# A change to a kernel

A Trainium2 kernel in raw Bass. Each change is traced through the code before it is run; then its result is given, and at the end why.

## The inputs

From the reference program:

~~~python
D_MODEL = 1024
BATCH = 1
SEQ = 512
DEPTH = 2
N_ATTN_HEADS = 4
QK_NOPE_DIM = 128
QK_ROPE_DIM = 64
QK_HEAD_DIM = QK_NOPE_DIM + QK_ROPE_DIM
V_HEAD_DIM = 128
Q_RANK = 256
KV_RANK = 128
ATTN_WIDTH = N_ATTN_HEADS * V_HEAD_DIM
ROPE_THETA = 10000.0
Q_BLOCK = 128
CONV_CH = 512
CONV_WIDTH = 31
CONV_PAD = CONV_WIDTH // 2
D_MIX = ATTN_WIDTH + CONV_CH
IN_WIDTH = Q_RANK + KV_RANK + QK_ROPE_DIM + 2 * CONV_CH
N_EXPERTS = 16
CAPACITY_FACTOR = 2
EXPERT_FF = 1024
N_MOD = 6
EPS = 1e-6
DEPTH_2 = 1
N_MEM = 256
CHUNK = 128
A_GROUPS = 8
A_WIDTH = 1024
A_GROUP_DIM = A_WIDTH // A_GROUPS
B_HEADS = 10
B_WIDTH = 1280
B_HEAD_DIM = B_WIDTH // B_HEADS
CONV_WIDTH_2 = 4
LRU_C = 8.0
C_HEADS = 4
C_HEAD_DIM = 256
C_WIDTH = C_HEADS * C_HEAD_DIM
N_BRANCH = 3
IN_WIDTH_2 = 2 * A_WIDTH + 2 * B_WIDTH + C_WIDTH + N_BRANCH * D_MODEL
SPLIT_POINTS = (A_WIDTH, 2 * A_WIDTH, 2 * A_WIDTH + B_WIDTH, 2 * A_WIDTH + 2 * B_WIDTH,
                2 * A_WIDTH + 2 * B_WIDTH + C_WIDTH)
def setup_inputs(seed=0):
    out = dict(first_inputs(seed))
    for name, value in second_inputs(seed + 1).items():
        if name != "x":
            out[name + "_2"] = value
    return out
def setup_inputs(seed=0):
    import zlib
    import numpy as np
    out = dict(_drawn_inputs(seed))
    spreads = {}
    factors = {'q_latent_g': 8.0,
     'kv_latent_g': 3.834,
     'q_head_g': 7.658,
     'k_head_g': 7.41,
     'conv_b': 5.205,
     'conv_norm_b': 8.0}
    for name, (base, spread) in spreads.items():
        noise = np.random.default_rng([zlib.crc32(name.encode()), seed]).standard_normal(out[name].shape)
        drawn = base * np.exp(spread * noise) if base else spread * noise
        out[name] = __import__('jax').numpy.asarray(drawn.astype(out[name].dtype))
    for name, factor in factors.items():
        out[name] = (out[name] * factor).astype(out[name].dtype)
    return out
~~~

## The kernel

This version passes the check below. Parts that the changes do not touch are left out, as marked.

~~~python
import math
from contextlib import ExitStack
import concourse.bass as bass
from concourse import mybir
F32 = mybir.dt.float32
I32 = mybir.dt.int32
ALU = mybir.AluOpType
ACT = mybir.ActivationFunctionType
AX_X = mybir.AxisListType.X
P = 128
D = 1024
KT = D // P
S = 512
# ... lines 14 to 20 left out
CT = CONV_CH // P
PAD = TAPS // 2
YW = S + 2 * PAD
EXPERTS, CAP = 16, 64
PAIRS = EXPERTS // 2
IN_ORDER = (0, 1, 2, 3, 4, 5, 8, 9, 10, 11, 6, 7)
# ... lines 27 to 115 left out
def load_mixer(sp, A, M, ahead):
    src = A["w_kv_2"][0].rearrange("(k p) n -> p k n", p=P)
    for i in range(SLOTS):
        sp.dma_start(first_mixer_chunk(M, i), src[:, :, 2 * P * i:2 * P * (i + 1)]).then_inc(ahead["slot_in"][i], 16)
# ... lines 120 to 126 left out
    for name in ("b_o_2", "ln_in_g_2", "ln_in_b_2", "ln_mem_g_2", "ln_mem_b_2", "ln1_g_2", "ln1_b_2", "ln2_g_2", "ln2_b_2"):
        src = A[name] if len(A[name].shape) == 1 else A[name].rearrange("a d -> (a d)")
        sp.dma_start(rows2[row:row + KT, :], src.rearrange("(k p) -> k p", p=P)).then_inc(ahead["rows_in2"], 16)
        row += KT
def prologue(nc, A, sem, M):
# ... lines 132 to 146 left out
    with nc.Block() as block:
# ... lines 148 to 190 left out
        def _(dve):
# ... lines 192 to 202 left out
            step(dve.tensor_scalar(turns, turns, ROUND, None, ALU.subtract))
            for part in (TWO_PI_A, TWO_PI_B, TWO_PI_C):
                step.settle()
                step(dve.scalar_tensor_tensor(ang, turns, -part, ang, ALU.mult, ALU.add))
# ... lines 207 to 220 left out
def layer(nc, A, sem, M, l, ahead):
# ... lines 222 to 329 left out
    with nc.Block() as block:
# ... lines 331 to 397 left out
        def _(pool):
# ... lines 399 to 405 left out
            def outputs_rest(n, first):
# ... lines 407 to 409 left out
                pool.tensor_tensor(ye_lo, ye, ye_hi.bitcast(F32), ALU.subtract).then_inc(ye_lo_ready, 1)
# ... lines 411 to 413 left out
            with pool.If(l > DEPTH - 2):
                pool.wait_ge(kv_split, 1)
                pool.tensor_tensor(kv_low, h_tok[:, 0:SLOT], kv_high.bitcast(F32), ALU.subtract)
                for kt in range(KT):
                    pool.wait_ge(memT_split, kt + 1)
                    pool.tensor_tensor(memT_low[:, kt, :], memT[:, kt, :], memT_high[:, kt, :].bitcast(F32), ALU.subtract)
# ... lines 420 to 781 left out
        def _(act):
# ... lines 783 to 788 left out
            def w_in_split_tile(at_tile):
                i, high = IN_ORDER[at_tile], w_in_high[at_tile % 3]
# ... lines 791 to 794 left out
                if i < IN_TILES - 1:
                    act.activation(high, w_in[i], ACT.Copy).then_inc(w_in_split, 1)
                else:
                    act.activation(high.rearrange("p k (a n) -> p k a n", a=2),
# ... lines 799 to 831 left out
            for i in range(10):
                act.wait_ge(qk_mm, i + 1)
                src = ps[:, i % 6, :]
                if i < 6 and i % 3 < 2:
                    h = 2 * (i // 3) + i % 3
                    act.activation(sqs[:, h, :], src, ACT.Square)
                    act.activation(qn[:, h, :], src, ACT.Identity, scale=vec[:, QHG:QHG + 1]).then_inc(qk_ev, 1)
                elif i < 6:
                    act.activation(sqs[:, 4 + i // 3, :], src, ACT.Square)
                    act.activation(qr[:, i // 3, :], src, ACT.Identity, scale=vec[:, QRG:QRG + 1]).then_inc(qk_ev, 1)
                else:
                    act.activation(sqs[:, i, :], src, ACT.Square)
                    act.activation(kn[:, i - 6, :], src, ACT.Identity, scale=vec[:, KHG:KHG + 1]).then_inc(qk_ev, 1)
# ... lines 845 to 954 left out
        def _(dve):
# ... lines 956 to 974 left out
            def convolve():
                last = [0] * CT
                for n, (c, t) in enumerate(tap_order()):
                    w, src = convw[:, t * CT + c:t * CT + c + 1], ypad[:, c, t:t + S]
                    if t == 0:
                        dve.wait_ge(dve_proj, c + 1)
                        op = dve.tensor_scalar(acc[:, c, :], src, w, vec[:, CB + c:CB + c + 1], ALU.mult, ALU.add)
                    else:
                        dve.wait_ge(conv_tap, last[c])
                        op = dve.scalar_tensor_tensor(acc[:, c, :], src, w, acc[:, c, :], ALU.mult, ALU.add)
# ... lines 985 to 987 left out
            def w_in_rest(at_tile):
# ... lines 989 to 993 left out
                high = w_in_high[at_tile % 3].bitcast(F32)
                if i < IN_TILES - 1:
                    dve.tensor_tensor(w_in_low[i], w_in[i], high, ALU.subtract).then_inc(w_in_ready, 1)
                else:
                    dve.wait_ge(proj, IN_ORDER.index(2 * CT) + 1)
                    dve.tensor_tensor(w_in_low[2 * CT].rearrange("p k (a n) -> p k a n", a=2), w_in[i].unsqueeze(2).to_broadcast([P, KT, 2, ROPE]),
                                      high.rearrange("p k (a n) -> p k a n", a=2), ALU.subtract).then_inc(w_in_ready, 1)
            for i in range(2):
                w_in_rest(i)
            for kt in range(KT):
                dve.wait_ge(h_split, kt + 1)
                dve.tensor_tensor(h_low[:, kt, :], hT[:, kt, :], h_high[:, kt, :].bitcast(F32), ALU.subtract).then_inc(h_low_ready, 1)
# ... lines 1006 to 1064 left out
            def mix_rest(n):
# ... lines 1066 to 1069 left out
                dve.tensor_tensor(mix_low[:, kt, :], mix[:, kt, :], mix_high[:, kt, :].bitcast(F32), ALU.subtract).then_inc(mix_ready, 1)
            for i in range(4 * HEADS + 1):
# ... lines 1072 to 1092 left out
                if 7 <= i < 7 + KT:
                    kt = i - 7
                    dve.wait_ge(w_out_split, kt + 1)
                    dve.tensor_tensor(w_out_low[:, kt, :], w_out[:, kt, :], w_out_high[kt].bitcast(F32), ALU.subtract).then_inc(w_out_ready, 1)
# ... lines 1097 to 1128 left out
            dve.tensor_tensor(lg[:], lg[:], mx[:, 0:TT].unsqueeze(2).to_broadcast([P, TT, EXPERTS]), ALU.subtract).then_inc(r_sub, 1)
# ... lines 1130 to 1136 left out
            for n in range(CAP // 8):
                src = work if n else ps[0:EXPERTS, 6, :]
                step.settle()
                step(dve.max(top8[:], src))
                step.settle()
                step(dve.match_replace(work, top8[:], src, -1.0))
# ... lines 1143 to 1189 left out
            with dve.If(l > DEPTH - 2):
# ... lines 1191 to 1201 left out
                for t in range(MT):
                    dve.tensor_scalar(mem_tok[:, t], mem_tok[:, t], mem_mv[:, 2 * t:2 * t + 1], mem_rstd[:, t:t + 1], ALU.subtract, ALU.mult).then_inc(mem_norm, 1)
            pair_of_experts(PAIRS - 1, False, True)
            add_pair(PAIRS - 1)
def memory(nc, ctx):
# ... lines 1207 to 1209 left out
    for name, shape in dict(xT=[P, KT, S], const=[P, C_ALL], ones=[P, P]).items():
        M[name] = ctx.enter_context(nc.sbuf_tensor(name, shape, F32))
    return M
def memory1(nc, ctx, M):
    M = dict(M)
    shared = dict(hy=[P, 2 * KT * S], h_tok=[P, TT * D], one_hot_T=[P, EXPERTS * S], ring=[P, 6 * TT * D])
    with ExitStack() as rounded:
        halves = dict(ring=[P, 3 * TT * D], ring2=[P, 3 * TT * D])
        for name, shape in {**shared, **halves}.items():
            M[name + "_r"] = rounded.enter_context(nc.sbuf_tensor(name + "_r", shape, FR))
    for name, shape in dict(
# ... lines 1221 to 1225 left out
    ).items():
        M[name] = ctx.enter_context(nc.sbuf_tensor(name, shape, F32))
# ... lines 1228 to 1240 left out
SLOTS, SLOT = 4, KT * 2 * P
# ... lines 1242 to 1249 left out
def second(nc, A, sem, M, ahead_of):
# ... lines 1251 to 1287 left out
    w_split, w_ready, x_split, x_ready, u_split, u_low_ready, ob_split, ob_low_ready, y_split, y_low_ready, x_whole = (
        sem(n) for n in ("w_split", "w_ready", "x_split", "x_ready", "u_split", "u_low_ready", "ob_split", "ob_low_ready", "y_split", "y_low_ready", "x_whole"))
# ... lines 1290 to 1309 left out
    def chunk(src, used, count):
        chunks.append(src)
        last_use.append((used, count))
    CH_H, CH_V, CH_U, CH_K = {}, {}, {}, {}
    for h in range(B_HEADS):
        if h < 2:
            for n in (range(KV_BEFORE), range(KV_BEFORE, 8))[h]:
                CH_K[n] = len(chunks)
                chunk(cols("w_kv_2", 2 * P * n), kv_mm, 2 * n + 2)
        CH_H[h] = len(chunks)
        chunk(two("w_in_2", Z_X, B_W, h * P), bz_mm, 2 * h + 2)
        if h in V_SLOTS:
            n = V_SLOTS.index(h)
            CH_V[n] = len(chunks)
            chunk(cols("w_in_2", Z_V + 2 * P * n), v_mm, TT * (n + 1))
        if h in U_SLOTS:
            n = U_SLOTS.index(h)
            CH_U[n] = len(chunks)
            chunk(cols("w_in_2", Z_U + 2 * P * n), u_mm, 2 * n + 2)
    CH_MA = len(chunks)
    for n in range(4):
        chunk(cols("w_in_2", Z_M + 2 * P * n), mz_mm, 2 * n + 2)
        chunk(cols("p_a_2", 2 * P * n), m_mm, 2 * n + 2)
    CH_MB = len(chunks)
    for n in range(4):
        chunk(cols("w_in_2", Z_M + D + 2 * P * n), mz_mm, KT + 2 * n + 2)
        for dt in (2 * n, 2 * n + 1):
            chunk(cols("p_b_2", P * dt, P), m_mm, KT + dt + 1)
    CH_Q = len(chunks)
    for n in range(4):
        chunk(cols("w_in_2", Z_Q + 2 * P * n), q_mm, 2 * n + 2)
    CH_ZC = len(chunks)
    for n in range(4):
        chunk(cols("w_in_2", Z_M + 2 * D + 2 * P * n), mz_mm, 2 * KT + 2 * n + 2)
    CH_PC = len(chunks)
    for n in range(4):
        chunk(cols("p_c_2", 2 * P * n), m_mm, 2 * KT + 2 * n + 2)
    CH_O = len(chunks)
    for n in range(4):
        chunk(cols("w_o_2", 2 * P * n), wo_mm, 2 * n + 2)
    CH_E = len(chunks)
    def slot_of(tensors, i):
        src = chunks[i]
        k, n = src.shape[1], math.prod(src.shape[2:])
        return tensors[i % SLOTS][:, 0:k * n].rearrange("p (k n) -> p k n", k=k)
    def high_of(i):
        if i > 0:
            return slot_of(w_high, i)
        return ahead_of["halves"][0].rearrange("p (k n) -> p k n", k=KT)
    def low_half(i):
        if i > 0:
            return slot_of(w_low, i)
        return ahead_of["halves"][1].rearrange("p (k n) -> p k n", k=KT)
    def landed_chunk(i):
        return ahead_of["chunk"][i] if i < SLOTS else slot_of(raw, i)
    sizes = [16 * (2 if len(src.shape) == 4 else 1) for src in chunks]
    def landed(i):
        return sum(sizes[i % SLOTS:i + 1:SLOTS])
    with nc.Block() as block:
        @block.sync
        def _(sp):
            for a in range(GROUPS_A // 2):
                sp.dma_start(w_s[:, a], A["w_s_2"][0, 2 * a:2 * a + 2].rearrange("g t s -> t g s")).then_inc(ws_in, 16)
            sp.dma_start(w_a, A["w_a_2"][0].rearrange("h i j -> i h j")).then_inc(wab_in, 16)
            sp.dma_start(w_x, A["w_x_2"][0].rearrange("h i j -> i h j")).then_inc(wab_in, 16)
            for i, src in enumerate(chunks):
                if i < SLOTS:
                    continue
                if i == CH_ZC:
                    sp.wait_ge(m_mm, 2 * KT)
                    sp.wait_ge(kv_out, 16)
                    sp.dma_start(v[:], A["mem_kv"]).then_inc(kv_back, 16)
                sp.wait_ge(*last_use[i - SLOTS])
                dst = slot_of(raw, i)
                if len(src.shape) == 3:
                    sp.dma_start(dst, src).then_inc(slot_in[i % SLOTS], 16)
                else:
                    for a in range(2):
                        sp.dma_start(dst[:, :, a * P:(a + 1) * P], src[:, :, a, :]).then_inc(slot_in[i % SLOTS], 16)
                if i == CH_K[7] + SLOTS:
                    sp.wait_ge(kv_ready, 16)
                    sp.dma_start(A["mem_kv"], kv_whole).then_inc(kv_out, 16)
        @block.gpsimd
        def _(pool):
            for i in range(2):
                zero = pool.memset(xpad[i][:, 0:TAPS_B - 1], 0.0)
# ... lines 1396 to 1402 stand in the diff
                low(i, slot_of(w_low, i), landed_chunk(i), slot_of(w_high, i))
            pool.wait_ge(kv_mm, 16)
            for dst, src in ((bv_row, A["b_in_2"][:, Z_V:Z_V + A_W]), (lvg_row, A["ln_v_g_2"]), (lvb_row, A["ln_v_b_2"]),
                             (bs_row, A["b_s_2"].rearrange("a g t -> a (g t)"))):
                pool.dma_start(dst, src.to_broadcast([P, D])).then_inc(bc_in, 16)
            pool.wait_ge(ws_kept, 2)
            pool.affine_select(out=wT[:], in_=wT[:], compare_op=ALU.is_ge, fill=0.0, base=0, pattern=[[0, GROUPS_A], [1, P]], channel_multiplier=-1).then_inc(wT_ready, 1)
            pool.wait_ge(w_ready, CH_MA - 1)
            for i in range(CH_MA, CH_E):
                low(i, slot_of(w_low, i), landed_chunk(i), slot_of(w_high, i))
        @block.tensor
        def _(pe):
            def passes(out, terms, ready=None):
                for n, (s_high, s_low, m_high, m_low) in enumerate(terms):
                    if ready is not None:
                        pe.wait_ge(ready[0], ready[1] + (n + 1))
                    pe.matmul(out, s_high, m_high, start=(n == 0), stop=False)
                    pe.matmul(out, s_high, m_low, start=False, stop=False)
                    mm = pe.matmul(out, s_low, m_high, start=False, stop=(n == len(terms) - 1))
                return mm
            def feature_tile(bank, i, n, high, low, ready=None):
                pe.wait_ge(w_ready, i)
                h, l, tile = slot_of(w_high, i), slot_of(w_low, i), slice(n * P, (n + 1) * P)
                return passes(ps[:, bank, :], [(h[:, k, tile], l[:, k, tile], high[k], low[k]) for k in range(chunks[i].shape[1])], ready)
            def tiles(x):
                return [x[:, k, :] for k in range(x.shape[1])]
            def z_tile(bank, i, n, ready=None):
                return feature_tile(bank, i, n, tiles(x_high), tiles(x_low), ready)
            def turn_vectors():
                pe.wait_ge(rows_in2, 16 * 15)
                pe.transpose(ps[:, 6, 0:NV1], rows1[0:NV1, :], ident[0:NV1, 0:NV1]).then_inc(rows_turned, 1)
                pe.transpose(ps[:, 7, 0:NV2 - NV1], rows2[0:NV2 - NV1, :], ident[0:NV2 - NV1, 0:NV2 - NV1]).then_inc(rows_turned, 1)
            def norm_sum(x, kt):
                return pe.matmul(ps[:, 0, :], ones[:], x[:, kt, :], start=(kt == 0), stop=(kt == KT - 1))
            def kv_tile(i):
                if i >= 4:
                    pe.wait_ge(kv_ready, i - 3 if i < 2 * KV_BEFORE else i - 1)
                bank = 2 + i % 4 if i < 2 * KV_BEFORE else 4 + i % 2
                c = CH_K[i // 2]
                if c >= 1:
                    pe.wait_ge(w_ready, c)
                h, l, half = high_of(c), low_half(c), slice((i % 2) * P, (i % 2 + 1) * P)
                if i < KT:
                    mm = passes(ps[:, bank, 0:MEM], [(h[:, k, half], l[:, k, half], memT_high[:, k, :], memT_low[:, k, :]) for k in range(KT)])
                else:
                    mm = passes(ps[:, bank, 0:2 * P], [(memT_high[:, k, half], memT_low[:, k, half], h[:, k, :], l[:, k, :]) for k in range(KT)])
                mm.then_inc(kv_mm, 1)
            pe.wait_ge(mean_kept, 1)
            for g in range(TT):
                first = ident[:, GROUP * g:GROUP * g + 1].to_broadcast([P, P])
                mm = pe.matmul(ps[:, 0, g * P:(g + 1) * P], first, tmp[:, 5, 0:P], start=True, stop=True)
            mm.then_inc(mean_bc, 1)
            turn_vectors()
            for i in range(3):
                kv_tile(i)
            for kt in range(KT):
                pe.wait_ge(l_sq, kt + 1)
                for g in range(TT):
                    mm = pe.matmul(ps[GROUP * g:GROUP * (g + 1), 1, 0:P], ones[:, 0:GROUP], x_sq[:, kt, g * P:(g + 1) * P], start=(kt == 0), stop=(kt == KT - 1))
            mm.then_inc(l_ss, 1)
            kv_tile(3)
            pe.wait_ge(l_inv, 1)
            pe.wait_ge(l_dev, KT)
            for g in range(TT):
                first = ident[:, GROUP * g:GROUP * g + 1].to_broadcast([P, P])
                mm = pe.matmul(ps[:, 0, g * P:(g + 1) * P], first, tmp[:, 4, 0:P], start=True, stop=True)
            mm.then_inc(l_bc, 1)
            for i in range(4, 2 * KV_BEFORE):
                kv_tile(i)
            pe.wait_ge(vec2_ready, 2)
            def head_tile(h, part):
                i = 2 * h + part
                if i < 4:
                    pe.wait_ge(kv_ready, 16)
                else:
                    pe.wait_ge(bz_ev, i - 3)
                z_tile(2 + i % 4, CH_H[h], part).then_inc(bz_mm, 1)
            def first_head():
                pe.wait_ge(kv_ready, 2 * KV_BEFORE - 2)
                pe.wait_ge(w_ready, CH_H[0])
                high, low = slot_of(w_high, CH_H[0]), slot_of(w_low, CH_H[0])
                for k in range(KT):
                    pe.wait_ge(x_ready, k + 1)
                    for part in range(2):
                        tile = slice(part * P, (part + 1) * P)
                        pe.matmul(ps[:, 2 + part, :], high[:, k, tile], x_high[:, k, :], start=(k == 0), stop=False)
                        pe.matmul(ps[:, 2 + part, :], high[:, k, tile], x_low[:, k, :], start=False, stop=False)
                        mm = pe.matmul(ps[:, 2 + part, :], low[:, k, tile], x_high[:, k, :], start=False, stop=(k == KT - 1))
# ... lines 1491 to 1498 left out
            def v_tiles(n):
                pe.wait_ge(w_ready, CH_V[n])
# ... lines 1501 to 1506 left out
            def u_tiles(n):
                for part in range(2):
                    i = 2 * n + part
# ... lines 1510 to 1513 left out
                    z_tile(i % 2, CH_U[n], part).then_inc(u_mm, 1)
# ... lines 1515 to 1633 left out
        def _(act):
# ... lines 1635 to 1706 left out
            for h in range(B_HEADS):
# ... lines 1708 to 1738 left out
                if h - 1 in V_SLOTS:
                    n = V_SLOTS.index(h - 1)
                    for t in range(TT):
                        act.wait_ge(v_biased, TT * n + t + 1)
                        part = v3[:, t, n * 2 * P:(n + 1) * 2 * P]
                        act.activation(part, part, ACT.Gelu_apprx_tanh).then_inc(v_gelu, 1)
# ... lines 1745 to 1758 left out
            def merge_gate(n, src):
                if n >= 2:
                    act.wait_ge(m_y, n - 1)
                act.activation(gate_sg[n % 2], src, ACT.Sigmoid, bias=col(V_BIN + Z_M // P + n)).then_inc(m_sg, 1)
# ... lines 1763 to 1827 left out
        def _(dve):
# ... lines 1829 to 1842 left out
            def low_of(n):
                dve.wait_ge(w_split, n)
                dve.tensor_tensor(slot_of(w_low, n), landed_chunk(n), slot_of(w_high, n).bitcast(F32), ALU.subtract).then_inc(w_ready, 1)
            dve.tensor_scalar(tmp[:, 5, 0:P], ps[:, X_SUM, 0:P], 1.0 / D, None, ALU.mult).then_inc(mean_kept, 1)
            dve.wait_ge(mean_bc, 1)
            for kt in range(KT):
                dve.tensor_tensor(xT[:, kt, :], xT[:, kt, :], ps[:, 0, :], ALU.subtract).then_inc(l_dev, 1)
# ... lines 1850 to 1853 left out
            for n in range(KT + 3):
# ... lines 1855 to 1860 left out
                dve.tensor_tensor(x_low[:, kt, :], xT[:, kt, :], x_high[:, kt, :].bitcast(F32), ALU.subtract).then_inc(x_ready, 1)
# ... lines 1862 to 1889 left out
            def head_conv(h):
# ... lines 1891 to 1893 left out
                x, src = xc[h % 2], xpad[h % 2]
                for t in range(TAPS_B):
                    w = col(V_CW + t * B_HEADS + h)
                    if t == 0:
                        step(dve.tensor_scalar(x, src[:, 0:S], w, col(V_CB + h), ALU.mult, ALU.add))
                    else:
                        step.settle()
                        op = dve.scalar_tensor_tensor(x, src[:, t:t + S], w, x, ALU.mult, ALU.add)
# ... lines 1902 to 1925 left out
            def v_norm(t):
                step(dve.scalar_tensor_tensor(v3[:, t], v3[:, t], small[:, 8 + 2 * t:9 + 2 * t], lvg_row, ALU.subtract, ALU.mult))
# ... lines 1928 to 1937 left out
            def u_rest(k):
                dve.wait_ge(u_split, k + 1)
                dve.tensor_tensor(u_low[:, k, :], u[:, k, :], act_high[:, k, :].bitcast(F32), ALU.subtract).then_inc(u_low_ready, 1)
            dve.wait_ge(w_ready, KV_BEFORE - 1)
# ... lines 1942 to 1996 left out
            def merge(branch):
                for dt in range(KT):
# ... lines 1999 to 2002 left out
                    if branch == 0:
                        dve.tensor_tensor(y[:, dt, :], sg, out, ALU.mult).then_inc(m_y, 1)
                        if dt >= 3:
                            for h in (2 * (dt - 3), 2 * (dt - 3) + 1):
                                dve.wait_ge(ob_split, h + 1)
                                dve.tensor_tensor(ob_low[:, h, :], ob[:, h, :], ob_high[h].bitcast(F32), ALU.subtract).then_inc(ob_low_ready, 1)
# ... lines 2009 to 2014 left out
            def whole_rest(kt):
                dve.wait_ge(y_split, kt + 1)
                dve.tensor_tensor(y_low[:, kt, :], y[:, kt, :], y_high[:, kt, :].bitcast(F32), ALU.subtract).then_inc(y_low_ready, 1)
            merge(0)
            merge(1)
            def oc_rest(h):
                dve.wait_ge(oc_ready, h + 1)
                for k in (2 * h, 2 * h + 1):
                    dve.tensor_tensor(u_low[:, k, :], u[:, k, :], act_high[:, k, :].bitcast(F32), ALU.subtract).then_inc(u_low_ready, 1)
# ... lines 2024 to 2054 left out
RING = 7
# ... lines 2056 to 2070 left out
def sparse(nc, A, sem, M):
# ... lines 2072 to 2075 left out
    raw, low, high = ([M[name][:, i * SLOT:(i + 1) * SLOT] for i in range(RING)] for name in ("ring3", "ring3_r", "ring3_high"))
# ... lines 2077 to 2108 left out
    chunk_used, w_split, w_ready = sem("chunk_used3"), sem("w_split3"), sem("w_ready3")
# ... lines 2110 to 2124 left out
    with nc.Block() as block:
        @block.sync
        def _(sp):
# ... lines 2128 to 2135 left out
            for q, (kind, n) in enumerate(order):
# ... lines 2137 to 2142 left out
                if kind == "down":
                    src = A["w_down_2"][0, expert].rearrange("e (k p) n -> p (e k) n", p=P)
                    sp.dma_start(down_view(raw, n), src).then_inc(slot_in[q % RING], 16)
                else:
                    k0 = 0 if kind == "up0" else 4
                    src = A["w_up_2"][0, expert].rearrange("e (k p) n -> p (e k) n", p=P)
                    sp.dma_start(up_view(raw, kind, n), src[:, k0:k0 + 4]).then_inc(slot_in[q % RING], 16)
# ... lines 2150 to 2180 left out
        def _(pe):
# ... lines 2182 to 2241 left out
            def up(n, half):
                i, kind = n // PER_GROUP, f"up{half}"
                pe.wait_ge(w_ready, split_no[kind, n])
# ... lines 2245 to 2248 left out
                h, l = up_view(high, kind, n), up_view(low, kind, n)
# ... lines 2250 to 2263 left out
            def down(n):
# ... lines 2265 to 2268 left out
                if is_split("down", n):
                    pe.wait_ge(w_ready, split_no["down", n])
                    pe.wait_ge(hidT_low, sum(is_split("down", m) for m in range(n + 1)))
                    h, l = down_view(high, n), down_view(low, n)
# ... lines 2273 to 2297 left out
        def _(act):
# ... lines 2299 to 2327 left out
            def split(kind, n):
                act.wait_ge(*landed(kind, n))
                q = place[kind, n] % RING
                act.activation(high[q], raw[q], ACT.Copy).then_inc(w_split, 1)
# ... lines 2332 to 2363 left out
        def _(dve):
# ... lines 2365 to 2389 left out
            dve.tensor_tensor(ex, gl[:, :, 0:4], wide(top), ALU.subtract).then_inc(g_sub, 1)
# ... lines 2391 to 2396 left out
            dve.tensor_tensor(inner, inner, wide(top), ALU.subtract).then_inc(e_sub, 1)
# ... lines 2398 to 2407 left out
            op(dve.tensor_tensor(toff, tend, tiles, ALU.subtract))
# ... lines 2409 to 2437 left out
            def split_rest(kind, n):
# ... lines 2439 to 2441 left out
                dve.tensor_tensor(low[q], raw[q], high[q].bitcast(F32), ALU.subtract).then_inc(w_ready, 1)
            def tokens_rest(i):
                for half in range(2):
                    dve.wait_ge(xh_ready, 2 * i + half + 1)
                    ks = slice(4 * half, 4 * half + 4)
                    dve.tensor_tensor(xl[i % 2][:, ks, :], ps[:, 6 + half, :].rearrange("p (k n) -> p k n", k=4), xh[i % 2][:, ks, :].bitcast(F32), ALU.subtract).then_inc(xl_ready, 1)
# ... lines 2448 to 2461 left out
            def finish_y(i):
# ... lines 2463 to 2465 left out
                op(dve.scalar_tensor_tensor(yt[i % 2], yt[i % 2], V["mv"][:, 0:1], gain_row, ALU.subtract, ALU.mult))
# ... lines 2467 to 2476 left out
            for n in range(UNITS + 2):
# ... lines 2478 to 2489 left out
                if 1 <= n <= UNITS and is_split("down", n - 1):
                    dve.wait_ge(hidT_ready, n)
                    dve.tensor_tensor(hTl[(n - 1) % 2], ps[:, 4 + (n - 1) % 2, 0:2 * P].rearrange("p (k n) -> p k n", k=2), hTh[(n - 1) % 2].bitcast(F32), ALU.subtract).then_inc(hidT_low, 1)
# ... lines 2493 to 2499 left out
def memory3(nc, ctx, M):
    M = dict(M)
    shared = dict(ring3=[P, RING * SLOT])
    with ExitStack() as rounded:
        for name, shape in shared.items():
            M[name + "_r"] = rounded.enter_context(nc.sbuf_tensor(name + "_r", shape, FR))
    for name, shape in shared.items():
        M[name] = ctx.enter_context(nc.sbuf_tensor(name, shape, F32))
    for name, shape in dict(ring3_high=[P, RING * SLOT], xg_high=[P, 2, KT, P], xg_low=[P, 2, KT, P], hidT_high=[P, 2, 2, P], hidT_low=[P, 2, 2, P]).items():
        M[name] = ctx.enter_context(nc.sbuf_tensor(name, shape, FR))
    for name, shape in dict(xtok=[P, TT, D], route=[P, sum(ROUTE.values())], w_r2=[P, KT, GROUP], xg=[P, 2, D], yt=[P, 2, D], sg3=[P, 2, FF2],
                            hid3=[P, 2, FF2], hidT=[P, 2, 2, P], rows3=[P, 2 * D]).items():
        M[name] = ctx.enter_context(nc.sbuf_tensor(name, shape, F32))
    M["route_i"] = ctx.enter_context(nc.sbuf_tensor("route_i", [P, 3 * TILES], I32))
    return M
def memory2(nc, ctx, M):
    M = dict(M)
    shared = dict(u=[P, KT, S], y=[P, KT, S], raw=[P, SLOTS * SLOT], wT=[P, GROUPS_A, P], ob=[P, B_HEADS, S], v=[P, TT * D], tmp=[P, 8 * S + 2 * (S + TAPS_B - 1)])
    with ExitStack() as rounded:
        for name, shape in shared.items():
            M[name + "_r"] = rounded.enter_context(nc.sbuf_tensor(name + "_r", shape, FR))
    for name, shape in shared.items():
        M[name] = ctx.enter_context(nc.sbuf_tensor(name, shape, F32))
    for name, shape in dict(w_high=[P, SLOTS * SLOT], x_high=[P, KT, S], act_high=[P, KT, S]).items():
        M[name] = ctx.enter_context(nc.sbuf_tensor(name, shape, FR))
    for name, shape in dict(lru=[P, 6, B_HEADS], small=[P, 112], vec2=[P, NV2]).items():
        M[name] = ctx.enter_context(nc.sbuf_tensor(name, shape, F32))
# ... lines 2527 to 2554 left out
def constants():
    import numpy as np
    c = np.zeros((P, C_ALL), np.float32)
    part = np.arange(P)
# ... lines 2559 to 2563 left out
    c[:, C_SLOT:C_SLOT + P] = part % CAP + 1
    c[:, C_PSLOT] = part % CAP + 1
    freq = np.float32(1.0) / np.float32(10000.0) ** (np.arange(0, ROPE, 2, dtype=np.float32) / np.float32(ROPE))
    c[:, C_PAIR + GROUP // 2:C_PAIR + GROUP] = 1.0
    c[:, C_FREQ] = freq[part % half]
    c[:, C_EPS6], c[:, C_EPS5] = EPS, 1e-5
    return c
def kernel(**inputs):
# ... lines 2572 to 2577 left out
    for name, value in [*inputs.items(), ("const", constants())]:
        a = _np.ascontiguousarray(value)
        arrays[f"in_{name}"] = a
        A[name] = nc.dram_tensor(f"in_{name}", a.shape, _mybir.dt.from_np(a.dtype), kind="ExternalInput").ap()
# ... lines 2582 to 2587 left out
~~~

## The check

Each version is built for the chip and then run in the instruction-level simulator with its race detector on. The run must end, and the outputs must be finite and agree with the reference within bounds. A version can fail by a data race, a semaphore race, a deadlock, NaN or inf, wrong values, a read of memory that it has not written, or a refusal by the build. The simulator fills memory that was never written with NaN and refuses most reads of bytes that still belong to an earlier tile.

## Change 1, to the kernel above

~~~diff
--- before.py
+++ after.py
@@ -1396,7 +1396,9 @@
             zero.then_inc(pads_zero, 1)
             def low(i, dst, src, high):
                 pool.wait_ge(w_split, i)
-                pool.tensor_tensor(dst, src, high.bitcast(F32), ALU.subtract).then_inc(w_ready, 1)
+                for a in range(0, KT, 2):
+                    part = pool.tensor_tensor(dst[:, a:a + 2], src[:, a:a + 2], high[:, a:a + 2].bitcast(F32), ALU.subtract)
+                part.then_inc(w_ready, 1)
             for i in range(1, KV_BEFORE):
                 if i >= 2:
                     pool.wait_ge(w_ready, i - 1)
~~~

### Trace

1. There is one hunk, inside Pool's `low(i, dst, src, high)`. One `tensor_tensor` subtract over the whole chunk becomes four, over `a` = 0, 2, 4, 6, each on `[:, a:a + 2]` of dim 1 of `dst`, `src` and `high`. `w_ready` is incremented once, by the fourth. The buffers touched are the `w_low`, `w_high` and raw slots (or the ahead chunk for i < 4). Every Pool call of `low` is affected.

2. Semaphore counts: `part.then_inc(w_ready, 1)` stands after the loop, so each chunk still adds exactly 1. The waits `pe.wait_ge(w_ready, i)` and `pool.wait_ge(w_ready, CH_MA - 1)` keep their values. No deadlock comes from the count.

3. Does the fourth instruction's increment cover the three before it? The Trainium skill's GPSIMD page says that each Q7 core starts instruction N+1 when it has finished its share of N, and that an instruction completes only when all eight cores have signalled done, with write data landed. A core serves the same 16 partitions in each of the four, and the slices are disjoint in the free dimension. None reads what another core wrote. When the fourth completes, each core has finished the earlier three, so the increment covers them.

4. Operand legality: `dst[:, a:a + 2]` of a `[P, k, n]` view gives `[P, 2, n]`, unit step in n, partitions from dim 0. The operands are in SBUF, with the same dtypes as before. `KT` is D // P = 8 and is in scope. This is legal on Pool.

5. Does `range(0, KT, 2)` cover dim 1 of every chunk? `slot_of` takes `k, n = src.shape[1], math.prod(src.shape[2:])`, so k follows the source and is not fixed at 8. Early calls, `for i in range(1, KV_BEFORE)`, take "w_kv_2" chunks: 1024 rows, k = 8, n = 256. Slices 0:2, 2:4, 4:6, 6:8 cover all of it.

6. The later calls are `for i in range(CH_MA, CH_E)`. Counting chunks before it: 8 of kv, 10 of heads, and 4 each of V and U (A_WIDTH / 256, as `Z_V + 2 * P * n` steps) give CH_MA = 26. Then come 8 chunks of w_in and "p_a_2", all 1024 rows, k = 8, so CH_MB = 34.

7. From 34: chunk 34 is w_in, chunks 35 and 36 are `cols("p_b_2", P * dt, P)`. The second branch has B_WIDTH = 1280 and B_HEADS = 10, so "p_b_2" contracts 10 tiles of 128 rows. The body of `cols` is left out, but the width P fits this: 10 × 256 = 2560 would exceed SLOT = 2048, while 10 × 128 = 1280 fits. So k = 10, n = 128.

8. Run chunk 35: a = 0, 2, 4, 6 write dim-1 indices 0 to 7, that is elements 0..1023 of the slot. Indices 8 and 9, elements 1024..1279, are never subtracted. The old single instruction covered them. The same holds for all eight p_b chunks.

9. Are indices 8 and 9 read? `feature_tile` builds terms `for k in range(chunks[i].shape[1])`, and the moving operand has ten heads (`ob_low[:, h, :]`, `ob_high[h]`). The lines that issue the second merge's matmuls are left out, yet `merge(1)` and `last_use` (`m_mm`, KT + dt + 1) show that each p_b chunk is consumed. The pass `pe.matmul(out, s_low, m_high, ...)` therefore takes `l[:, 8]` and `l[:, 9]`.

10. What do these bytes hold? `memory2` allocates "raw", its FR twin "raw_r" in the space released by `rounded`, and "w_high"; no separate `w_low` is listed. `sparse` pairs "ring3" and "ring3_r" as raw and low. The binding of `w_low` in `second` is left out, but this layout points to low lying over raw. Then elements 1024..1279 still hold the full weights from the DMA, and high × x plus raw × x makes heads 8 and 9 count about twice. Were the slot separate, it would hold an older chunk's low parts, a smaller error.

11. Is it NaN or an unwritten read? Over raw, the DMA wrote those bytes, and `w_split` then `w_ready` order it before PE. In a separate slot, earlier 2048-element chunks filled them. The values are finite. The remaining chunks (w_q, z_c, p_c with 1024 rows, w_o) have k = 8 and close.

12. Forecast: the semaphores and ordering hold, and no race is seen. The certain fault is the two uncovered tiles in each p_b chunk, which make branch B's projection wrong by about a doubling of two heads in ten, feeding `y` and then the router. The run should end with finite but wrong outputs.

Verdict before the run: it gives wrong values (chance of passing: 4 in 100).

### Result

The version read memory that it had not written, or went out of bounds.

~~~text
RuntimeError: Attempt to read data for sbuf tensor raw_r (id: 36) accessed memory that's potentially conflicting with
  - raw (line 2524, 
~~~

## Trying a fix

Steps 8 to 10 found it. The cut message's `raw` line 2524 is `memory2`'s shared F32 allocation, two lines lower after the change; `raw_r`, id 36, is its FR twin. A repair must subtract all `k` tiles; `dst.shape[1]` supplies each chunk's count.

~~~diff
--- before.py
+++ after.py
@@ -1397,5 +1397,5 @@
             def low(i, dst, src, high):
                 pool.wait_ge(w_split, i)
-                for a in range(0, KT, 2):
+                for a in range(0, dst.shape[1], 2):
                     part = pool.tensor_tensor(dst[:, a:a + 2], src[:, a:a + 2], high[:, a:a + 2].bitcast(F32), ALU.subtract)
                 part.then_inc(w_ready, 1)
~~~

`dst` comes from `slot_of`, so its dim 1 is the chunk's own `k`: 8 gives four subtracts, and 10 gives five that reach tiles 8 and 9. Both are even, so no slice overruns. `w_ready` still rises once per chunk, on the last subtract. The remaining risk is a race report on the subtracts without an increment, but the `xpad` memsets already signal in this way, so a pass is likely. Chance of passing: 92 in 100.

The patched version passed the check.

The run confirms that slicing up to `dst.shape[1]` passes; the patched version was not run on a chip. It cures the fault: the missing subtracts now run, with no added wait. The sliced Pool subtract and its single increment stay, and nothing is given up. The count 10 in the forecast rests on the left-out body of `cols`, and the try takes the layout of `w_low` over raw from step 10. The printed lines show no second place to mend.

## Why change 1 failed

The rule, taken from the message and the stated check, is that the simulator refuses most reads under one tensor of bytes last written under another tensor that shares them. Before the change, one `tensor_tensor` over the whole of `dst` wrote every tile of the chunk under the second name, whatever its `k`.

On a chip (not run) the matmul would take the full weights as the low part and give wrong values, so harm follows from the code.

The trace in hindsight. Steps 5 to 9 found the cause, and step 10 also found that low likely lies over raw. Step 11 went wrong: "Over raw, the DMA wrote those bytes, and `w_split` then `w_ready` order it before PE." The write and its order are as stated, but the step assumed that any earlier write makes a read acceptable. The stated check also "refuses most reads of bytes that still belong to an earlier tile", and `memory2` gives the two views different names. That pointed to a refused read before the run. Step 12's wrong values are what a chip would likely give, not what the simulator reported. The counts in step 6 (`CH_MA` = 26, `CH_MB` = 34) rest on `V_SLOTS` and `U_SLOTS` having four entries each, which is not printed, but the fault does not depend on them.

To carry over. When one instruction over a whole view is cut into slices, compare the loop bound with the view's own shape for every caller. Where two named tensors share bytes, check that every element read under one name was last written under that name.
